# A change to a kernel

A Trainium2 kernel in Tile. Each change is traced through the code before it is run; then its result is given, and at the end why.

## The reference

~~~python
import numpy as np
def setup_inputs():
    batch, m, k, n = 16, 512, 1024, 768
    return {
        "x": np.random.randn(batch, m, k).astype(np.float32),
        "w1": np.random.randn(k, n).astype(np.float32),
        "w2": np.random.randn(k, n).astype(np.float32),
    }
def reference(x: np.ndarray, w1: np.ndarray, w2: np.ndarray) -> np.ndarray:
    y1 = np.matmul(x, w1)
    y2 = np.matmul(x, w2)
    return (np.tanh(y1) * y2).astype(np.float32)
import numpy as _np_drawn
_drawn = setup_inputs
def setup_inputs():
    _np_drawn.random.seed(238801550)
    return _drawn()
~~~

## The kernel

This version passes the check below.

~~~python
from contextlib import ExitStack
import concourse.bass as bass
import concourse.tile as tile
from concourse import mybir
from concourse._compat import with_exitstack
ACT = mybir.ActivationFunctionType
ALU = mybir.AluOpType
@with_exitstack
def kernel_body(
    ctx: ExitStack,
    tc: tile.TileContext,
    x: bass.AP,
    w1: bass.AP,
    w2: bass.AP,
    out: bass.AP,
):
    nc = tc.nc
    P = 128
    B, M, K = x.shape
    _, N = w1.shape
    BM = B * M
    KO = K // P
    KH = KO // 2
    MT = BM // P
    Q = N // 2
    CH = 256
    NC = N // CH
    HEAD = 6
    PAIRS = (MT - HEAD) // 2
    bf16 = mybir.dt.bfloat16
    f16 = mybir.dt.float16
    f32 = mybir.dt.float32
    i32 = mybir.dt.int32
    xf = x.flatten_outer_dims().rearrange("(mt p) k -> mt p k", p=P)
    of = out.flatten_outer_dims().rearrange("(mt p) n -> mt p n", p=P)
    wr = [w.rearrange("(ko ki) n -> ki ko n", ki=P) for w in (w1, w2)]
    pool = lambda name, bufs: ctx.enter_context(tc.tile_pool(name=name, bufs=bufs))
    once = pool("once", 1)
    xfpool = pool("xf", 4)
    xhpool = pool("xh", 4)
    xtpool = pool("xt", 8)
    spool = pool("s", 3)
    htpool = pool("ht", 2)
    opool = pool("o", 4)
    smpool = pool("sm", 4)
    pspool = ctx.enter_context(tc.tile_pool(name="ps", bufs=1, space=bass.MemoryType.PSUM))
    banks = [pspool.tile([P, 512], f32, name=f"bank{i}") for i in range(8)]
    pin = tc.keep_in_program_order
    head_stack = ExitStack()
    head = head_stack.enter_context(tc.tile_pool(name="head", bufs=1, side="right"))
    w_f = [head.tile([P, KO, N], f32, name=f"wf{t}") for t in range(2)]
    w_b = [head.tile([P, NC, 2, CH], bf16, name=f"wb{k}") for k in range(KO)]
    asum_w = once.tile([P, 2, KO], f32, name="asum_w")
    junk = once.tile([P, K], bf16, name="junk")
    ones = once.tile([P, P], f32, name="ones")
    wt = [{n: (head if n == "b12" else once).tile([P, KH, Q], f16, name=f"{n}_{t}") for n in ("b11", "b12", "b21", "b22", "t1", "t2", "t3", "t4")}
          for t in range(2)]
    pin(nc.vector.memset(ones, 1.0))
    hx = {}
    def load_head_x(mt):
        x_b = xhpool.tile([P, K], bf16, tag="xh", name="x_b")
        pin(nc.gpsimd.dma_start(x_b, xf[mt]))
        xT = xtpool.tile([P, KO, P], bf16, tag="xT", name="xTb")
        pin(nc.sync.dma_start_transpose(xT, x_b))
        hx[mt] = xT
    def load_w(t, k):
        pin(nc.sync.dma_start(w_f[t][:, k, :], wr[t][:, k, :]))
    def prep_w(t, k):
        pin(nc.vector.tensor_copy(w_b[k][:, :, t, :], w_f[t][:, k, :].rearrange("p (c j) -> p c j", j=CH)))
        pin(nc.scalar.activation(junk[:, :N], w_f[t][:, k, :], ACT.Abs, accum_out=asum_w[:, t, k:k + 1]))
    xs = {}
    xts = {}
    pair_sum = {}
    pair_p = {}
    pair_r = {}
    def load_x(mt):
        t = xfpool.tile([P, K], f32, tag="xf", name="x_f")
        pin(nc.gpsimd.dma_start(t, xf[mt]))
        xs[mt] = t
    def abs_x(i, h):
        if h == 0:
            pair_sum[i] = smpool.tile([P, 2], f32, tag="asum", name="asum")
        pin(nc.scalar.activation(junk, xs[HEAD + 2 * i + h], ACT.Abs, accum_out=pair_sum[i][:, h:h + 1]))
    def powers(total, n, tag):
        p = smpool.tile([P, n], f32, tag=tag, name=tag)
        pin(nc.vector.tensor_scalar(p.bitcast(i32), total.bitcast(i32), 0x7F800000, None, ALU.bitwise_and))
        pin(nc.vector.tensor_scalar(p, p, 2.0 ** -100, 2.0 ** 100, ALU.max, ALU.min))
        r = smpool.tile([P, n], f32, tag=tag + "r", name=tag + "r")
        pin(nc.vector.reciprocal(r, p))
        return p, r
    def scale_x(i):
        pair_p[i], pair_r[i] = powers(pair_sum[i], 2, "p")
    def cast_x(i, h):
        mt = HEAD + 2 * i + h
        xh = xhpool.tile([P, K], f16, tag="xh", name="x_h")
        pin(nc.vector.tensor_scalar(xh, xs.pop(mt), pair_r[i][:, h:h + 1], 2.0 ** 12, ALU.mult, ALU.mult))
        xT = xtpool.tile([P, KO, P], f16, tag="xT", name="xT")
        pin(nc.sync.dma_start_transpose(xT, xh))
        xts[mt] = xT
    st = {}
    def blocks(i):
        u, l = xts.pop(HEAD + 2 * i), xts.pop(HEAD + 2 * i + 1)
        st[i, "a11"], st[i, "a12"] = u[:, :KH, :], u[:, KH:, :]
        st[i, "a21"], st[i, "a22"] = l[:, :KH, :], l[:, KH:, :]
    def s_block(i, n):
        s = spool.tile([P, KH, P], f16, tag=n, name=n)
        a, b, op = {"s1": ("a21", "a22", ALU.add), "s2": ("s1", "a11", ALU.subtract),
                    "s3": ("a11", "a21", ALU.subtract), "s4": ("a12", "s2", ALU.subtract)}[n]
        pin(nc.vector.tensor_tensor(s, st[i, a], st[i, b], op))
        st[i, n] = s
    rs = {}
    def out_scales(i, h):
        r = smpool.tile([P, 2], f32, tag=f"out_r{h}", name="out_r")
        pin(nc.vector.tensor_scalar(r, w_inv, pair_p[i][:, h:h + 1], None, ALU.mult))
        rs[i, h] = r
    PRODUCTS = {"p1": ("a11", "b11"), "p2": ("a12", "b21"), "p3": ("s4", "b22"), "p4": ("a22", "t4"),
                "p5": ("s1", "t1"), "p6": ("s2", "t2"), "p7": ("s3", "t3")}
    def product(i, t, n, bank, start, stop):
        a, b = PRODUCTS[n]
        for k in range(KH):
            pin(nc.tensor.matmul(bank[:, :Q], st[i, a][:, k, :], wt[t][b][:, k, :],
                                 start=start and k == 0, stop=stop and k == KH - 1,
                                 skip_group_check=True))
    for mt in range(2):
        load_head_x(mt)
    load_w(0, 0)
    load_w(1, 0)
    for mt in range(2, 4):
        load_head_x(mt)
    for k in range(1, KO):
        for t in range(2):
            load_w(t, k)
    for mt in range(4, HEAD):
        load_head_x(mt)
    for mt in range(HEAD, HEAD + 4):
        load_x(mt)
    for k in range(KO):
        for t in range(2):
            prep_w(t, k)
    ho = {}
    def head_mm(bank, mt, k, c):
        pin(nc.tensor.matmul(bank, hx[mt][:, k, :], w_b[k][:, c, :, :].rearrange("p h j -> p (h j)"),
                             start=k == 0, stop=k == KO - 1))
    def head_finish(bank, mt, c):
        if mt not in ho:
            ho[mt] = opool.tile([P, N], f32, tag="o", name="o")
        t1 = htpool.tile([P, CH], f32, tag="th", name="th")
        pin(nc.scalar.activation(t1[:, :CH], bank[:, :CH], ACT.Tanh))
        pin(nc.vector.tensor_tensor(ho[mt][:, c * CH:(c + 1) * CH], t1[:, :CH], bank[:, CH:], ALU.mult))
    for k in range(KO):
        for mt in range(4):
            for c in range(2):
                head_mm(banks[2 * mt + c], mt, k, c)
    tot = smpool.tile([P, 2], f32, tag="tot", name="tot")
    pin(nc.vector.tensor_reduce(tot, asum_w, mybir.AxisListType.X, ALU.add))
    for c in range(2):
        head_finish(banks[c], 0, c)
    pin(nc.tensor.matmul(banks[0][:, :2], ones, tot, start=True, stop=True))
    tot_all = smpool.tile([P, 2], f32, tag="tot", name="tot")
    pin(nc.vector.tensor_copy(tot_all, banks[0][:, :2]))
    w_p, w_r = powers(tot_all, 2, "wp")
    w_inv = once.tile([P, 2], f32, name="w_inv")
    pin(nc.vector.tensor_scalar(w_inv, w_p, 2.0 ** -24, None, ALU.mult))
    w_scale = once.tile([P, 2], f32, name="w_scale")
    pin(nc.vector.tensor_scalar(w_scale, w_r, 2.0 ** 12, None, ALU.mult))
    for mt in range(1, 4):
        for c in range(2):
            head_finish(banks[2 * mt + c], mt, c)
    for mt in range(4):
        for k in range(KO):
            head_mm(banks[1 + mt], mt, k, 2)
        head_finish(banks[1 + mt], mt, 2)
        pin(nc.sync.dma_start(of[mt], ho.pop(mt)))
    def cast_w(t, n, eng):
        kh, nh = int(n[1]) - 1, int(n[2]) - 1
        src = w_f[t][:, kh * KH:(kh + 1) * KH, nh * Q:(nh + 1) * Q]
        if eng == "dve":
            pin(nc.vector.tensor_scalar(wt[t][n], src, w_scale[:, t:t + 1], None, ALU.mult))
        else:
            pin(nc.scalar.activation(wt[t][n], src, ACT.Copy, scale=w_scale[:, t:t + 1]))
    def t_block(t, n):
        a, b = {"t1": ("b12", "b11"), "t2": ("b22", "t1"), "t3": ("b22", "b12"), "t4": ("b21", "t2")}[n]
        pin(nc.vector.tensor_tensor(wt[t][n], wt[t][a], wt[t][b], ALU.subtract))
    for i in range(2):
        for h in range(2):
            abs_x(i, h)
        scale_x(i)
        for h in range(2):
            cast_x(i, h)
    for n in ("b11", "b12", "b21", "b22"):
        cast_w(1, n, "act")
    for n in ("b11", "b12"):
        cast_w(0, n, "dve")
    t_block(0, "t1")
    for n in ("b21", "b22"):
        cast_w(0, n, "dve")
    for n in ("t2", "t3", "t4"):
        t_block(0, n)
    for mt in range(4, HEAD):
        for c in range(NC):
            b = banks[(3 * mt + c) % 8]
            for k in range(KO):
                head_mm(b, mt, k, c)
            head_finish(b, mt, c)
        pin(nc.sync.dma_start(of[mt], ho.pop(mt)))
    for n in ("t1", "t2", "t3", "t4"):
        t_block(1, n)
    head_stack.close()
    cpool = ctx.enter_context(tc.tile_pool(name="c", bufs=2, side="right", reuse_waits="tile"))
    tpool = ctx.enter_context(tc.tile_pool(name="t", bufs=2, side="right", reuse_waits="tile"))
    events = []
    def at(time, fn, *args):
        events.append((time, len(events), fn, args))
    UNITS = 2 * PAIRS
    ub = {}
    outs = {}
    tanhs = {}
    def op_seed(u):
        pin(nc.scalar.activation(ub[u]["b"][:, :Q], ub[u]["a"][:, :Q], ACT.Copy))
    def copy_out(u, bank, name):
        c = cpool.tile([P, Q], f32, tag=name, name=name)
        pin(nc.scalar.activation(c, ub[u][bank][:, :Q], ACT.Copy))
        ub[u][name] = c
    def add_out(u, bank, other, name):
        c = cpool.tile([P, Q], f32, tag=name, name=name)
        pin(nc.vector.tensor_tensor(c, ub[u][bank][:, :Q], ub[u][other], ALU.add))
        ub[u][name] = c
    def final(u, src, h, q, last):
        i, t = divmod(u, 2)
        v = ub[u][src][:, :Q]
        if t == 0:
            th = tpool.tile([P, Q], f32, tag=f"th{h}{q}", name="th")
            pin(nc.scalar.activation(th, v, ACT.Tanh, scale=rs[i, h][:, 0:1]))
            tanhs[i, h, q] = th
        else:
            if (i, h) not in outs:
                outs[i, h] = opool.tile([P, N], f32, tag="o", name="o")
            o = outs[i, h]
            pin(nc.vector.scalar_tensor_tensor(o[:, q * Q:(q + 1) * Q], v, rs[i, h][:, 1:2],
                                               tanhs.pop((i, h, q)), ALU.mult, ALU.mult))
            if last:
                pin(nc.sync.dma_start(of[HEAD + 2 * i + h], o))
    def begin(u):
        ub[u] = {"a": banks[u % 2], "b": banks[2 + u % 2], "d": banks[4 + u % 2]}
    for u in range(UNITS):
        i, t = divmod(u, 2)
        z = 7 * u
        at(z - 6.5, begin, u)
        at(z - 6, product, i, t, "p1", 0, True, False)
        at(z - 5, op_seed, u)
        at(z - 3, product, i, t, "p5", 2, True, False)
        at(z - 2, copy_out, u, "d", "s5")
        at(z - 2, product, i, t, "p2", 0, False, True)
        at(z - 1, final, u, "a", 0, 0, False)
        at(z, product, i, t, "p6", 1, False, False)
        at(z + 1, copy_out, u, "b", "u2")
        at(z + 2, product, i, t, "p3", 2, False, True)
        at(z + 3, add_out, u, "d", "u2", "c12")
        at(z + 3, product, i, t, "p7", 1, False, False)
        at(z + 4, add_out, u, "b", "s5", "c22")
        at(z + 4.5, final, u, "c12", 0, 1, True)
        at(z + 5.5, final, u, "c22", 1, 1, False)
        at(z + 6, product, i, t, "p4", 1, False, True)
        at(z + 7, final, u, "b", 1, 0, True)
    for i in range(PAIRS):
        z = 14 * i - 6
        for h in range(2):
            at(z - 1.4 + 0.1 * h, out_scales, i, h)
        at(z - 7, blocks, i)
        for j, n in enumerate(("s1", "s2", "s3", "s4")):
            at(z - 6.5 + 1.3 * j, s_block, i, n)
        if i >= 2:
            for h in range(2):
                at(z - 42 + 4 * h, load_x, HEAD + 2 * i + h)
                at(z - 30 + 4 * h, abs_x, i, h)
            at(z - 25, scale_x, i)
            for h in range(2):
                at(z - 24 + 4 * h, cast_x, i, h)
    real = product
    def product(i, t, n, which, start, stop):
        u = 2 * i + t
        real(i, t, n, ub[u]["abd"[which]], start, stop)
    for _, _, fn, args in sorted(events, key=lambda e: e[:2]):
        (product if fn is real else fn)(*args)
_INS = ['x', 'w1', 'w2']
_OUTS = [((16, 512, 768), 'float32')]
def kernel(**inputs):
    import numpy as _np
    import concourse.bacc as _bacc
    import concourse.tile as _tile
    from concourse import mybir as _mybir
    from concourse.bass_utils import run_bass_kernel_spmd as _run
    nc = _bacc.Bacc("TRN2", target_bir_lowering=False, num_devices=1)
    arrays, args = {}, []
    for name in _INS:
        a = _np.ascontiguousarray(inputs[name])
        if a.dtype.kind in "iu":
            a = a.astype(_np.int64)
        arrays[f"in_{name}_dram"] = a
        args.append(nc.dram_tensor(f"in_{name}_dram", a.shape, _mybir.dt.from_np(a.dtype), kind="ExternalInput").ap())
    for i, (shape, dtype) in enumerate(_OUTS):
        dt = _mybir.dt.from_np(_np.dtype(dtype))
        args.append(nc.dram_tensor(f"out_{i}_dram", shape, dt, kind="ExternalOutput").ap())
    with _tile.TileContext(nc) as tc:
        kernel_body(tc, *args)
    r = _run(nc, [arrays], core_ids=[0])
    got = tuple(r.results[0][f"out_{i}_dram"] for i in range(len(_OUTS)))
    return got[0]
~~~

## The check

Each version is built for the chip and then run in the instruction-level simulator with its race detector on. The run must end, and the outputs must be finite and agree with the reference within bounds. A version can fail by a data race, a semaphore race, a deadlock, NaN or inf, wrong values, a read of memory that it has not written, or a refusal by the build. The simulator fills memory that was never written with NaN and refuses most reads of bytes that still belong to an earlier tile. Tile gives a tile its slot at its first write; tiles of one tag take their slots in the order in which the code first writes them, while other ready work may be reordered; a deadlock over slots is found when the kernel is built.

## Change 1, to the kernel above

~~~diff
--- before.py
+++ after.py
@@ -3,6 +3,7 @@
 import concourse.tile as tile
 from concourse import mybir
 from concourse._compat import with_exitstack
+from concourse.masks import make_identity
 ACT = mybir.ActivationFunctionType
 ALU = mybir.AluOpType
 @with_exitstack
@@ -36,12 +37,12 @@
     wr = [w.rearrange("(ko ki) n -> ki ko n", ki=P) for w in (w1, w2)]
     pool = lambda name, bufs: ctx.enter_context(tc.tile_pool(name=name, bufs=bufs))
     once = pool("once", 1)
-    xfpool = pool("xf", 4)
+    xfpool = pool("xf", 6)
     xhpool = pool("xh", 4)
-    xtpool = pool("xt", 8)
+    xtpool = pool("xt", 10)
+    htpool = pool("ht", 2)
+    hopool = pool("ho", 4)
     spool = pool("s", 3)
-    htpool = pool("ht", 2)
-    opool = pool("o", 4)
     smpool = pool("sm", 4)
     pspool = ctx.enter_context(tc.tile_pool(name="ps", bufs=1, space=bass.MemoryType.PSUM))
     banks = [pspool.tile([P, 512], f32, name=f"bank{i}") for i in range(8)]
@@ -50,24 +51,94 @@
     head = head_stack.enter_context(tc.tile_pool(name="head", bufs=1, side="right"))
     w_f = [head.tile([P, KO, N], f32, name=f"wf{t}") for t in range(2)]
     w_b = [head.tile([P, NC, 2, CH], bf16, name=f"wb{k}") for k in range(KO)]
-    asum_w = once.tile([P, 2, KO], f32, name="asum_w")
-    junk = once.tile([P, K], bf16, name="junk")
+    asum_w = once.tile([P, 2, KO + 1], f32, name="asum_w")
+    junk = once.tile([P, 2 * K], bf16, name="junk")
     ones = once.tile([P, P], f32, name="ones")
-    wt = [{n: (head if n == "b12" else once).tile([P, KH, Q], f16, name=f"{n}_{t}") for n in ("b11", "b12", "b21", "b22", "t1", "t2", "t3", "t4")}
+    ident = once.tile([P, P], bf16, name="ident")
+    wt = [{n: (head if n == "b12" else once).tile([P, KH, Q], f16, name=f"{n}_{t}")
+           for n in ("b11", "b12", "b21", "b22", "t1", "t2", "t3", "t4")}
           for t in range(2)]
-    pin(nc.vector.memset(ones, 1.0))
-    hx = {}
+    make_identity(nc, ident)
+    nc.gpsimd.memset(ones, 1.0)
+    events = []
+    def at(time, fn, *args):
+        events.append((time, len(events), fn, args))
+    def emit():
+        for _, _, fn, args in sorted(events, key=lambda e: e[:2]):
+            fn(*args)
+        events.clear()
+    WA = 2 * CH
+    hf, hb, hx, ho = {}, {}, {}, {}
     def load_head_x(mt):
-        x_b = xhpool.tile([P, K], bf16, tag="xh", name="x_b")
-        pin(nc.gpsimd.dma_start(x_b, xf[mt]))
-        xT = xtpool.tile([P, KO, P], bf16, tag="xT", name="xTb")
-        pin(nc.sync.dma_start_transpose(xT, x_b))
-        hx[mt] = xT
-    def load_w(t, k):
-        pin(nc.sync.dma_start(w_f[t][:, k, :], wr[t][:, k, :]))
-    def prep_w(t, k):
-        pin(nc.vector.tensor_copy(w_b[k][:, :, t, :], w_f[t][:, k, :].rearrange("p (c j) -> p c j", j=CH)))
-        pin(nc.scalar.activation(junk[:, :N], w_f[t][:, k, :], ACT.Abs, accum_out=asum_w[:, t, k:k + 1]))
+        hf[mt] = xfpool.tile([P, K], f32, tag="xf", name="x_f")
+        pin(nc.sync.dma_start(hf[mt], xf[mt]))
+    def cast_head_x(mt):
+        hb[mt] = xhpool.tile([P, K], bf16, tag="xh", name="x_b")
+        pin(nc.vector.tensor_copy(hb[mt], hf.pop(mt)))
+    def pe_transpose(mt, bank):
+        b = bank.bitcast(bf16)
+        for k in range(KO):
+            pin(nc.tensor.transpose(b[:, k * P:(k + 1) * P], hb[mt][:, k * P:(k + 1) * P], ident))
+    def evacuate(mt, bank):
+        hx[mt] = xtpool.tile([P, KO, P], bf16, tag="xT", name="xTb")
+        pin(nc.vector.tensor_copy(hx[mt].rearrange("p k m -> p (k m)"), bank.bitcast(bf16)))
+    def dma_transpose_head(mt):
+        hx[mt] = xtpool.tile([P, KO, P], bf16, tag="xT", name="xTb")
+        pin(nc.sync.dma_start_transpose(hx[mt], hb[mt]))
+    def load_wa(t, k):
+        pin(nc.sync.dma_start(w_f[t][:, k, :WA], wr[t][:, k, :WA]))
+    def load_wb(t):
+        pin(nc.sync.dma_start(w_f[t][:, :, WA:], wr[t][:, :, WA:]))
+    def cast_wa(t, k):
+        pin(nc.vector.tensor_copy(w_b[k][:, :2, t, :], w_f[t][:, k, :WA].rearrange("p (c j) -> p c j", j=CH)))
+    def cast_wb(t, k):
+        pin(nc.vector.tensor_copy(w_b[k][:, 2, t, :], w_f[t][:, k, WA:]))
+    def abs_wa(t, k):
+        pin(nc.scalar.activation(junk[:, :WA], w_f[t][:, k, :WA], ACT.Abs, accum_out=asum_w[:, t, k:k + 1]))
+    def abs_wb(t):
+        if t == 0:
+            pin(nc.scalar.activation(junk.rearrange("p (k j) -> p k j", j=CH), w_f[t][:, :, WA:], ACT.Abs,
+                                     accum_out=asum_w[:, t, KO:]))
+        else:
+            pin(nc.vector.tensor_reduce(asum_w[:, t, KO:], w_f[t][:, :, WA:], mybir.AxisListType.XY,
+                                        ALU.add, apply_absolute_value=True))
+    def head_mm(bank, mt, k, c):
+        pin(nc.tensor.matmul(bank, hx[mt][:, k, :], w_b[k][:, c, :, :].rearrange("p h j -> p (h j)"),
+                             start=k == 0, stop=k == KO - 1))
+    def head_tanh(bank, mt, c):
+        if mt not in ho:
+            ho[mt] = hopool.tile([P, N], f32, tag="o", name="o")
+        t1 = htpool.tile([P, CH], f32, tag="th", name="th")
+        pin(nc.scalar.activation(t1, bank[:, :CH], ACT.Tanh))
+        hf[mt, c] = t1
+    def head_mul(bank, mt, c):
+        pin(nc.vector.tensor_tensor(ho[mt][:, c * CH:(c + 1) * CH], hf.pop((mt, c)), bank[:, CH:], ALU.mult))
+    def head_store(mt):
+        pin(nc.sync.dma_start(of[mt], ho.pop(mt)))
+    ws = {}
+    def sum_w_partitions():
+        ws["tot"] = smpool.tile([P, 2], f32, tag="tot", name="tot")
+        pin(nc.vector.tensor_reduce(ws["tot"], asum_w, mybir.AxisListType.X, ALU.add))
+    def sum_w_all(bank):
+        pin(nc.tensor.matmul(bank[:, :2], ones, ws["tot"], start=True, stop=True))
+    def scale_w(bank):
+        tot = smpool.tile([P, 2], f32, tag="tot", name="tot")
+        pin(nc.vector.tensor_copy(tot, bank[:, :2]))
+        p, r = powers(tot, 2, "wp")
+        ws["inv"] = once.tile([P, 2], f32, name="w_inv")
+        pin(nc.vector.tensor_scalar(ws["inv"], p, 2.0 ** -24, None, ALU.mult))
+        ws["scale"] = once.tile([P, 2], f32, name="w_scale")
+        pin(nc.vector.tensor_scalar(ws["scale"], r, 2.0 ** 12, None, ALU.mult))
+    def cast_w(t, n, eng):
+        kh, nh = int(n[1]) - 1, int(n[2]) - 1
+        src = w_f[t][:, kh * KH:(kh + 1) * KH, nh * Q:(nh + 1) * Q]
+        if eng == "dve":
+            pin(nc.vector.tensor_scalar(wt[t][n], src, ws["scale"][:, t:t + 1], None, ALU.mult))
+        else:
+            pin(nc.scalar.activation(wt[t][n], src, ACT.Copy, scale=ws["scale"][:, t:t + 1]))
+    def t_block(t, n):
+        a, b = {"t1": ("b12", "b11"), "t2": ("b22", "t1"), "t3": ("b22", "b12"), "t4": ("b21", "t2")}[n]
+        pin(nc.vector.tensor_tensor(wt[t][n], wt[t][a], wt[t][b], ALU.subtract))
     xs = {}
     xts = {}
     pair_sum = {}
@@ -75,12 +146,12 @@
     pair_r = {}
     def load_x(mt):
         t = xfpool.tile([P, K], f32, tag="xf", name="x_f")
-        pin(nc.gpsimd.dma_start(t, xf[mt]))
+        pin(nc.sync.dma_start(t, xf[mt]))
         xs[mt] = t
     def abs_x(i, h):
         if h == 0:
             pair_sum[i] = smpool.tile([P, 2], f32, tag="asum", name="asum")
-        pin(nc.scalar.activation(junk, xs[HEAD + 2 * i + h], ACT.Abs, accum_out=pair_sum[i][:, h:h + 1]))
+        pin(nc.scalar.activation(junk[:, :K], xs[HEAD + 2 * i + h], ACT.Abs, accum_out=pair_sum[i][:, h:h + 1]))
     def powers(total, n, tag):
         p = smpool.tile([P, n], f32, tag=tag, name=tag)
         pin(nc.vector.tensor_scalar(p.bitcast(i32), total.bitcast(i32), 0x7F800000, None, ALU.bitwise_and))
@@ -111,7 +182,7 @@
     rs = {}
     def out_scales(i, h):
         r = smpool.tile([P, 2], f32, tag=f"out_r{h}", name="out_r")
-        pin(nc.vector.tensor_scalar(r, w_inv, pair_p[i][:, h:h + 1], None, ALU.mult))
+        pin(nc.vector.tensor_scalar(r, ws["inv"], pair_p[i][:, h:h + 1], None, ALU.mult))
         rs[i, h] = r
     PRODUCTS = {"p1": ("a11", "b11"), "p2": ("a12", "b21"), "p3": ("s4", "b22"), "p4": ("a22", "t4"),
                 "p5": ("s1", "t1"), "p6": ("s2", "t2"), "p7": ("s3", "t3")}
@@ -121,167 +192,144 @@
             pin(nc.tensor.matmul(bank[:, :Q], st[i, a][:, k, :], wt[t][b][:, k, :],
                                  start=start and k == 0, stop=stop and k == KH - 1,
                                  skip_group_check=True))
-    for mt in range(2):
-        load_head_x(mt)
-    load_w(0, 0)
-    load_w(1, 0)
-    for mt in range(2, 4):
-        load_head_x(mt)
-    for k in range(1, KO):
-        for t in range(2):
-            load_w(t, k)
-    for mt in range(4, HEAD):
-        load_head_x(mt)
-    for mt in range(HEAD, HEAD + 4):
-        load_x(mt)
+    x_due = (4.5, 7.0, 10.0, 13.0)
+    w_due = [6.0, 8.5, 11.5, 14.5, 16.0, 17.5, 19.0, 20.5]
+    for mt in range(4):
+        at(-2 + x_due[mt] / 100, load_head_x, mt)
+        at(x_due[mt], cast_head_x, mt)
+        at(x_due[mt] + 0.7, pe_transpose, mt, banks[6 + mt % 2])
+        at(x_due[mt] + 1.2, evacuate, mt, banks[6 + mt % 2])
     for k in range(KO):
         for t in range(2):
-            prep_w(t, k)
-    ho = {}
-    def head_mm(bank, mt, k, c):
-        pin(nc.tensor.matmul(bank, hx[mt][:, k, :], w_b[k][:, c, :, :].rearrange("p h j -> p (h j)"),
-                             start=k == 0, stop=k == KO - 1))
-    def head_finish(bank, mt, c):
-        if mt not in ho:
-            ho[mt] = opool.tile([P, N], f32, tag="o", name="o")
-        t1 = htpool.tile([P, CH], f32, tag="th", name="th")
-        pin(nc.scalar.activation(t1[:, :CH], bank[:, :CH], ACT.Tanh))
-        pin(nc.vector.tensor_tensor(ho[mt][:, c * CH:(c + 1) * CH], t1[:, :CH], bank[:, CH:], ALU.mult))
-    for k in range(KO):
+            at(-2 + w_due[k] / 100 + t / 1000, load_wa, t, k)
+            at(w_due[k] + 0.1 * t, cast_wa, t, k)
+            at(w_due[k] + 0.1 * t, abs_wa, t, k)
         for mt in range(4):
+            due = max(w_due[k] + 0.4, x_due[mt] + 2.0)
             for c in range(2):
-                head_mm(banks[2 * mt + c], mt, k, c)
-    tot = smpool.tile([P, 2], f32, tag="tot", name="tot")
-    pin(nc.vector.tensor_reduce(tot, asum_w, mybir.AxisListType.X, ALU.add))
-    for c in range(2):
-        head_finish(banks[c], 0, c)
-    pin(nc.tensor.matmul(banks[0][:, :2], ones, tot, start=True, stop=True))
-    tot_all = smpool.tile([P, 2], f32, tag="tot", name="tot")
-    pin(nc.vector.tensor_copy(tot_all, banks[0][:, :2]))
-    w_p, w_r = powers(tot_all, 2, "wp")
-    w_inv = once.tile([P, 2], f32, name="w_inv")
-    pin(nc.vector.tensor_scalar(w_inv, w_p, 2.0 ** -24, None, ALU.mult))
-    w_scale = once.tile([P, 2], f32, name="w_scale")
-    pin(nc.vector.tensor_scalar(w_scale, w_r, 2.0 ** 12, None, ALU.mult))
-    for mt in range(1, 4):
+                at(due + 0.01 * k + 0.001 * mt, head_mm, banks[2 * mt + c], mt, k, c)
+    for t in range(2):
+        at(-1.7 + t / 1000, load_wb, t)
+        for k in range(KO):
+            at(22.5 + 1.5 * t + 0.05 * k, cast_wb, t, k)
+        at(23.5 + t, abs_wb, t)
+    for mt in range(4, HEAD):
+        at(-1.6 + mt / 1000, load_head_x, mt)
+        at(26.8 + 0.1 * mt, cast_head_x, mt)
+        at(27 + 0.1 * mt, dma_transpose_head, mt)
+    for mt in range(4):
         for c in range(2):
-            head_finish(banks[2 * mt + c], mt, c)
-    for mt in range(4):
+            at(22 + mt + 0.5 * c, head_tanh, banks[2 * mt + c], mt, c)
+            at(22.2 + mt + 0.5 * c, head_mul, banks[2 * mt + c], mt, c)
         for k in range(KO):
-            head_mm(banks[1 + mt], mt, k, 2)
-        head_finish(banks[1 + mt], mt, 2)
-        pin(nc.sync.dma_start(of[mt], ho.pop(mt)))
-    def cast_w(t, n, eng):
-        kh, nh = int(n[1]) - 1, int(n[2]) - 1
-        src = w_f[t][:, kh * KH:(kh + 1) * KH, nh * Q:(nh + 1) * Q]
-        if eng == "dve":
-            pin(nc.vector.tensor_scalar(wt[t][n], src, w_scale[:, t:t + 1], None, ALU.mult))
-        else:
-            pin(nc.scalar.activation(wt[t][n], src, ACT.Copy, scale=w_scale[:, t:t + 1]))
-    def t_block(t, n):
-        a, b = {"t1": ("b12", "b11"), "t2": ("b22", "t1"), "t3": ("b22", "b12"), "t4": ("b21", "t2")}[n]
-        pin(nc.vector.tensor_tensor(wt[t][n], wt[t][a], wt[t][b], ALU.subtract))
-    for i in range(2):
-        for h in range(2):
-            abs_x(i, h)
-        scale_x(i)
-        for h in range(2):
-            cast_x(i, h)
-    for n in ("b11", "b12", "b21", "b22"):
-        cast_w(1, n, "act")
-    for n in ("b11", "b12"):
-        cast_w(0, n, "dve")
-    t_block(0, "t1")
-    for n in ("b21", "b22"):
-        cast_w(0, n, "dve")
-    for n in ("t2", "t3", "t4"):
-        t_block(0, n)
+            at(25 + 1.7 * mt + 0.2 * k, head_mm, banks[2 * mt], mt, k, 2)
+        at(26.8 + 1.7 * mt, head_tanh, banks[2 * mt], mt, 2)
+        at(27 + 1.7 * mt, head_mul, banks[2 * mt], mt, 2)
+        at(29 + 1.7 * mt, head_store, mt)
+    at(25.5, sum_w_partitions)
+    at(27, sum_w_all, banks[7])
+    at(27.5, scale_w, banks[7])
+    for j, n in enumerate(("b22", "b21")):
+        at(28 + 1.6 * j, cast_w, 0, n, "act")
+    for j, n in enumerate(("b11", "b12")):
+        at(28 + 0.9 * j, cast_w, 0, n, "dve")
+    for j, n in enumerate(("t1", "t3", "t2", "t4")):
+        at(30 + 0.9 * j, t_block, 0, n)
+    for j, n in enumerate(("b11", "b12", "b22", "b21")):
+        at(33.3 + 1.6 * j, cast_w, 1, n, "act")
+    for j, n in enumerate(("t1", "t3", "t2", "t4")):
+        at((37, 38.6, 39, 40.2)[j], t_block, 1, n)
     for mt in range(4, HEAD):
         for c in range(NC):
-            b = banks[(3 * mt + c) % 8]
+            bank = banks[(1, 3, 5, 7, 0, 2)[3 * (mt - 4) + c]]
+            due = 32 + 5.2 * (mt - 4) + 1.73 * c
             for k in range(KO):
-                head_mm(b, mt, k, c)
-            head_finish(b, mt, c)
-        pin(nc.sync.dma_start(of[mt], ho.pop(mt)))
-    for n in ("t1", "t2", "t3", "t4"):
-        t_block(1, n)
-    head_stack.close()
-    cpool = ctx.enter_context(tc.tile_pool(name="c", bufs=2, side="right", reuse_waits="tile"))
-    tpool = ctx.enter_context(tc.tile_pool(name="t", bufs=2, side="right", reuse_waits="tile"))
-    events = []
-    def at(time, fn, *args):
-        events.append((time, len(events), fn, args))
+                at(due + 0.2 * k, head_mm, bank, mt, k, c)
+            at(due + 1.9, head_tanh, bank, mt, c)
+            at(due + 2.3, head_mul, bank, mt, c)
+        at(due + 3.5, head_store, mt)
+    SLOT = 0.65
+    ORIGIN = 46.5
     UNITS = 2 * PAIRS
+    cpool, tpool, opool = [], [], []
     ub = {}
     outs = {}
     tanhs = {}
     def op_seed(u):
         pin(nc.scalar.activation(ub[u]["b"][:, :Q], ub[u]["a"][:, :Q], ACT.Copy))
     def copy_out(u, bank, name):
-        c = cpool.tile([P, Q], f32, tag=name, name=name)
+        c = cpool[0].tile([P, Q], f32, tag=name, name=name)
         pin(nc.scalar.activation(c, ub[u][bank][:, :Q], ACT.Copy))
         ub[u][name] = c
     def add_out(u, bank, other, name):
-        c = cpool.tile([P, Q], f32, tag=name, name=name)
+        c = cpool[0].tile([P, Q], f32, tag=name, name=name)
         pin(nc.vector.tensor_tensor(c, ub[u][bank][:, :Q], ub[u][other], ALU.add))
         ub[u][name] = c
-    def final(u, src, h, q, last):
+    def final(u, src, h, q):
         i, t = divmod(u, 2)
         v = ub[u][src][:, :Q]
         if t == 0:
-            th = tpool.tile([P, Q], f32, tag=f"th{h}{q}", name="th")
+            th = tpool[0].tile([P, Q], f32, tag=f"th{h}{q}", name="th")
             pin(nc.scalar.activation(th, v, ACT.Tanh, scale=rs[i, h][:, 0:1]))
             tanhs[i, h, q] = th
         else:
             if (i, h) not in outs:
-                outs[i, h] = opool.tile([P, N], f32, tag="o", name="o")
+                outs[i, h] = opool[0].tile([P, N], f32, tag="o", name="o")
             o = outs[i, h]
             pin(nc.vector.scalar_tensor_tensor(o[:, q * Q:(q + 1) * Q], v, rs[i, h][:, 1:2],
                                                tanhs.pop((i, h, q)), ALU.mult, ALU.mult))
-            if last:
-                pin(nc.sync.dma_start(of[HEAD + 2 * i + h], o))
+    def store(i, h):
+        pin(nc.sync.dma_start(of[HEAD + 2 * i + h], outs.pop((i, h))))
     def begin(u):
         ub[u] = {"a": banks[u % 2], "b": banks[2 + u % 2], "d": banks[4 + u % 2]}
+    def steady_pools():
+        head_stack.close()
+        for store_in, name, bufs in ((cpool, "c", 2), (tpool, "t", 2), (opool, "o", 4)):
+            store_in.append(ctx.enter_context(
+                tc.tile_pool(name=name, bufs=bufs, side="right", reuse_waits="tile")))
+    def slot(z):
+        return ORIGIN + SLOT * z
+    def unit_product(u, n, which, start, stop):
+        product(u // 2, u % 2, n, ub[u][which], start, stop)
     for u in range(UNITS):
         i, t = divmod(u, 2)
         z = 7 * u
-        at(z - 6.5, begin, u)
-        at(z - 6, product, i, t, "p1", 0, True, False)
-        at(z - 5, op_seed, u)
-        at(z - 3, product, i, t, "p5", 2, True, False)
-        at(z - 2, copy_out, u, "d", "s5")
-        at(z - 2, product, i, t, "p2", 0, False, True)
-        at(z - 1, final, u, "a", 0, 0, False)
-        at(z, product, i, t, "p6", 1, False, False)
-        at(z + 1, copy_out, u, "b", "u2")
-        at(z + 2, product, i, t, "p3", 2, False, True)
-        at(z + 3, add_out, u, "d", "u2", "c12")
-        at(z + 3, product, i, t, "p7", 1, False, False)
-        at(z + 4, add_out, u, "b", "s5", "c22")
-        at(z + 4.5, final, u, "c12", 0, 1, True)
-        at(z + 5.5, final, u, "c22", 1, 1, False)
-        at(z + 6, product, i, t, "p4", 1, False, True)
-        at(z + 7, final, u, "b", 1, 0, True)
+        at(slot(z - 6.5), begin, u)
+        at(slot(z - 6), unit_product, u, "p1", "a", True, False)
+        at(slot(z - 5), op_seed, u)
+        at(slot(z - 3), unit_product, u, "p5", "d", True, False)
+        at(slot(z - 2), copy_out, u, "d", "s5")
+        at(slot(z - 2), unit_product, u, "p2", "a", False, True)
+        at(slot(z - 1), final, u, "a", 0, 0)
+        at(slot(z), unit_product, u, "p6", "b", False, False)
+        at(slot(z + 1), copy_out, u, "b", "u2")
+        at(slot(z + 2), unit_product, u, "p3", "d", False, True)
+        at(slot(z + 3), add_out, u, "d", "u2", "c12")
+        at(slot(z + 3), unit_product, u, "p7", "b", False, False)
+        at(slot(z + 4), add_out, u, "b", "s5", "c22")
+        at(slot(z + 4.5), final, u, "c12", 0, 1)
+        at(slot(z + 5.5), final, u, "c22", 1, 1)
+        at(slot(z + 6), unit_product, u, "p4", "b", False, True)
+        at(slot(z + 7), final, u, "b", 1, 0)
+        if t == 1:
+            at(slot(z + 7), store, i, 0)
+            at(slot(z + 9.5), store, i, 1)
     for i in range(PAIRS):
         z = 14 * i - 6
         for h in range(2):
-            at(z - 1.4 + 0.1 * h, out_scales, i, h)
-        at(z - 7, blocks, i)
+            at(slot(z - 1.4 + 0.1 * h), out_scales, i, h)
+        at(slot(z - 7), blocks, i)
         for j, n in enumerate(("s1", "s2", "s3", "s4")):
-            at(z - 6.5 + 1.3 * j, s_block, i, n)
-        if i >= 2:
-            for h in range(2):
-                at(z - 42 + 4 * h, load_x, HEAD + 2 * i + h)
-                at(z - 30 + 4 * h, abs_x, i, h)
-            at(z - 25, scale_x, i)
-            for h in range(2):
-                at(z - 24 + 4 * h, cast_x, i, h)
-    real = product
-    def product(i, t, n, which, start, stop):
-        u = 2 * i + t
-        real(i, t, n, ub[u]["abd"[which]], start, stop)
-    for _, _, fn, args in sorted(events, key=lambda e: e[:2]):
-        (product if fn is real else fn)(*args)
+            at(slot(z - 5.5 + 1.3 * j), s_block, i, n)
+        for h in range(2):
+            early = -1.5 + 0.1 * i if i < 2 else 0
+            at(early or slot(z - 54 + 4 * h), load_x, HEAD + 2 * i + h)
+            at(max(slot(z - 36 + 4 * h), 30 + 1.2 * h + 0.1 * i), abs_x, i, h)
+        at(max(slot(z - 31), 32 + 0.1 * i), scale_x, i)
+        for h in range(2):
+            at(max(slot(z - 30 + 4 * h), 32 + h + 0.1 * i), cast_x, i, h)
+    at(slot(-2.2), steady_pools)
+    emit()
 _INS = ['x', 'w1', 'w2']
 _OUTS = [((16, 512, 768), 'float32')]
 def kernel(**inputs):
~~~

### Trace

1. The diff, in order.
   - Imports `make_identity`; adds `ident` [128,128] bf16.
   - Pools: `xf` 4→6, `xt` 8→10; `opool` moves to the late right side; new `ho` (4); `junk` doubled; `asum_w` gains a column.
   - Head x: sync load in f32, DVE cast, then PE transposes through banks 6 and 7 (mt 0–3) or DMA transpose (mt 4, 5).
   - w is split at `WA`=512, with new casts and abs sums.
   - `load_x` moves to sync; `w_inv`/`w_scale` become `ws[...]`.
   - Emission after `make_identity` and the `ones` memset becomes a sorted event list; head banks are renumbered; steady pools open at `slot(-2.2)`; stores become separate events.

2. Is there space, in bytes per partition? `once`: 14 blocks × 3072 = 43008, `junk` 4096, `ones` 512, `ident` 256, `asum_w` 96 padded, two scales 64: 48032. `xf` 24576, `xh` 8192, `xt` 20480, `ht` 2048, `ho` 12288, `s` 4×3×1024 = 12288, `sm` 8 tags × 4 × 32 = 1024. That is 128928. `head`: `w_f` 49152, `w_b` 24576, two b12 6144: 79872. Total 208800. The Trainium skill's SBUF page gives about 208 KiB usable, so about 4,000 remain. Later c, t and o take 12288 each, 36864, inside the 79872 that was freed.

3. PE transpose operands. `b = bank.bitcast(bf16)` is [128,1024]; eight 128-column outputs fill 2048 bytes, one bank. Input, identity and output are bf16. Rows are even, contiguous and 4-byte aligned, the case where the skill's PSUM page says each element lands at its own address. Output k holds x[m, k*128+ki] at [ki, m], the layout `head_mm` reads. VectorE may read bf16 from PSUM. `ident` and `ones` come from gpsimd into SBUF before their tracked readers.

4. Do transposes collide with accumulations in banks 6 and 7? Transposes run at 5.2, 7.7, 10.7, 13.7 and evacuations at 5.7, 8.2, 11.2, 14.2. mt=3 uses banks 6 and 7 from `x_due[3] + 2.0` = 15. A transpose clears the bank's bits, but no group is open there before 15. Tile orders the engines by its bank tracking.

5. Is k=0 first in every head group? For mt=3, k=0..3 are due at 15.0 plus 0.01k, then k=4 at 16.44, up to k=7 at 20.97. For mt=0: 6.5, then 8.91. Ascending; start and stop fall correctly. Each `cast_wa` at `w_due[k]` or +0.1 precedes +0.4.

6. xf slots: can sync lock? First writes run mt 0–3 (−1.955 to −1.87), 4, 5 (−1.596, −1.595), then `load_x` 6–9 at −1.5 and −1.4. The last four need the releases of `cast_head_x(0..3)`, at 4.5 to 13, later in program text. Sync stops at tile 6 only after all head x and w loads are issued. DVE work up to 13 needs those loads, PE transposes, and xt slots still free; nothing behind `load_x` on sync. So no cycle across queues. Tile 10 loads at `slot(-32)`=25.7, before `cast_head_x(4)` at 27.2; DVE up to 27.2 needs no later sync work either, since the mt 4 transpose comes at 27.4. This closes provided the pin orders each engine's queue; it is the one place where a first write precedes its predecessor's last reader in program order.

7. Later xf. Tiles 12, 13 load at 34.8 and 37.4, after casts of tiles 6 (32), 8 (32.2) and 7 (33). Tiles 14, 15 at 43.9 and 46.5 follow the cast of 9 at 34.8. Pair i≥2: load z−54, abs z−36 and z−32, scale z−31, cast z−30 and z−26, blocks z−7. Pair 0: abs 30 and 31.2, scale 32, cast 32 with a later index. All dictionary entries exist before use.

8. xt and xh. Six head tiles plus four fill ten xt slots. Pair 2 at 41.3 takes slots whose last reader, c=2 of mt 0, was at 26.4. Pair 5 at `slot(34)` follows pair 0's last product at `slot(13)`. xh slots turn over after the mt transposes.

9. Weight sums. `abs_wa` writes columns 0–7; `abs_wb` writes column 8 for t=0 by ACT (`junk` viewed [128,8,256]) and for t=1 by DVE over XY. All precede `sum_w_partitions` at 25.5, so all 18 floats are written. Columns 512 on are loaded by `load_wb`. The sum at 27 uses bank 7, whose last reader is `head_mul` mt=3, c=1 at 25.7; `scale_w` reads it at 27.5.

10. Weight blocks. t=0: casts 28 to 29.6; t1 30, t3 30.9, t2 31.8, t4 32.7, each after its sources. t=1: casts 33.3, 34.9, 36.5, 38.1; t1 37, t3 38.6, t2 39, t4 40.2 after b21 at 38.1.

11. Head banks late. c=2 of mt 0–3 reuses 0, 2, 4, 6 at 25, 26.7, 28.4, 30.1, after their multiplies at 22.2, 23.2, 24.2, 25.2; `cast_wb` ends at 24.35. mt 4 uses 1, 3, 5; mt 5 uses 7, 0, 2. `ho` tile 4 is first written at 34.3 after store 0 at 29. `ht` alternates tanh and multiply within its two slots.

12. Seeds: does `p6` with `start=False` add to the ScalarE copy? The PSUM page says ScalarE writes leave the bits, so bits must be set over 384 columns of banks 2 and 3. Bank 2 last gets mt 5 c=2 over 512 columns, with its multiply at 42.96, before `op_seed` at 43.25. Bank 3 gets mt 4 c=1 likewise. The [:, :2] sum touches bank 7 only, which units never use. Units never start a group in `b`, so bits stay set.

13. Right side. `steady_pools` fires at 45.07; the first c tile is written at 45.2. Head readers end earlier: t1 and t3 at 38.6, `w_b` at 42.06. `reuse_waits="tile"` orders the overlap. Store (i,0) at z+7 follows its halves (z−1, z+4.5); store (i,1) at z+9.5 follows z+5.5 and z+7.

14. Forecast: no fault follows from the printed lines. The riskiest access is `load_x` of tile 6 into a slot freed by a later-emitted cast; sync having issued every load that the cast needs closes it. Remaining doubt lies in pin semantics and the margin of about 4,000 bytes.

Verdict before the run: it passes the check (chance of passing: 78 in 100).

### Result

The version passed the check. It also gave the right result on a Trainium2 chip.

## Why change 1 passed

A near version deadlocked:

~~~text
DeadlockException: Deadlock detected!
Tile o_350 (needed by I-354, InstTensorTensor from kernel.py::115) is waiting for a slot of tag 'o' (without tag= or offset=, a tile's tag is its name) of pool 'ho' (bufs=3); all of that tag's slots are held by o_310, o_325, o_334.
Tile th_369 (needed by I-370, InstActivation from kernel.py::112) is waiting for a slot of tag 'th' (without tag= or offset=, a tile's tag is its name) of pool 'ht' (bufs=2); all of that tag's slots are held by th_351, th_356.
If the tiles on a line above must be live at the same time, raise bufs= for their tag or give some of them another tag.
  line 352, in kernel: with _tile.TileContext(nc) as tc:
~~~

From that version to this one:

~~~diff
--- before.py
+++ after.py
@@ -38,9 +38,9 @@
     pool = lambda name, bufs: ctx.enter_context(tc.tile_pool(name=name, bufs=bufs))
     once = pool("once", 1)
-    xfpool = pool("xf", 7)
+    xfpool = pool("xf", 6)
     xhpool = pool("xh", 4)
     xtpool = pool("xt", 10)
     htpool = pool("ht", 2)
-    hopool = pool("ho", 3)
+    hopool = pool("ho", 4)
     spool = pool("s", 3)
     smpool = pool("sm", 4)
~~~

The easiest place to break is the four head output tiles of mt 0–3, which are all live at once. Slots are given at first write, and the first write of `ho[mt]` is the c=0 multiply: `at(22.2 + mt + 0.5 * c, head_mul, ...)`, so 22.2, 23.2, 24.2 and 25.2. The earliest store is `head_store` of mt 0 at 29, and it needs that tile's c=2 multiply at 27. On VectorE, 27 comes after 25.2, and both are pinned. `hopool = pool("ho", 4)` gives mt 3 its own slot. The fifth tile is first written at 34.3, after that store.

With `pool("ho", 3)` the fourth tile waits for a store whose multiply is queued behind it. The message fits: `o_350` waits while `o_310`, `o_325` and `o_334` hold all three slots. By the emission order these are likely mt 3 and mt 0–2. Nothing on VectorE advances, so `th_351` and `th_356`, likely mt 3's two tanh tiles, stay held. `th_369`, likely mt 0's c=2, then finds no slot. That line is a consequence.

The other differing line, `xf` 7 to 6, is not named in the message. A version with four `ho` slots and 7 for `xf` was not run. The deciding rule, a slot at first write with pinned order on an engine, comes from the build's stated rules, the code and the message.

The trace in hindsight. The forecast was right. Step 11 decided the place where the near version failed, but only for the fifth tile: "`ho` tile 4 is first written at 34.3 after store 0 at 29". It did not state that four tiles are first written by 25.2, before any store, which is why three slots lock. Step 6 applied the same kind of check to `xf`, and step 14 named that as the riskiest access. The pass settles both open doubts of step 14: the build accepted the pinned order, and the tiles fitted, with about 4,000 bytes counted as left. Step 6's closing rested on the assumption that the pin orders each engine's queue. The trace named no fault.

To carry over. When pinned events are reordered by time, count the tiles of each tag first written before the earliest release. Check that this release does not need an instruction queued behind a waiting first write on the same engine.
